# A change to a kernel

A Trainium2 kernel in raw Bass. Each change is traced through the code before it is run; then its result is given, and at the end why.

## The inputs

From the reference program:

~~~python
D_MODEL = 2048
BATCH = 1
SEQ = 512
DEPTH = 2
DEC_BATCH = 8
DEC_SEQ = 4
PAST_LEN = 1024
PAGE_SIZE = 128
N_A_LAYERS = DEPTH // 2
N_B_LAYERS = DEPTH - N_A_LAYERS
D_RNN = (D_MODEL * 5) // 4
LRU_BLOCK = 256
N_LRU_BLOCKS = D_RNN // LRU_BLOCK
CONV_W = 4
LRU_C = 8.0
HEAD_DIM = 128
N_HEADS = D_MODEL // HEAD_DIM
KV_HEADS = 4
GROUP = N_HEADS // KV_HEADS
ATT_WIDTH = N_HEADS * HEAD_DIM
KV_WIDTH = KV_HEADS * HEAD_DIM
Q_BLOCK = 128
LOGIT_BIAS_INIT = -8.0
EPS = 1e-6
kernel_name = "yoco_rglru_stickbreaking_step"
~~~

The reference program's inputs, by name, type and shape:

~~~text
x_prompt: float32 [1, 512, 2048]
x_sample: float32 [8, 4, 2048]
cache_k: float32 [80, 128, 4, 128]
cache_v: float32 [80, 128, 4, 128]
state_conv: float32 [8, 1, 3, 2560]
state_h: float32 [8, 1, 2560]
page_table: int32 [8, 8]
g_pre: float32 [2, 2048]
g_post: float32 [2, 2048]
a_w_in: float32 [1, 2048, 5120]
a_conv_w: float32 [1, 4, 2560]
a_conv_b: float32 [1, 2560]
a_w_r: float32 [1, 10, 256, 256]
a_b_r: float32 [1, 2560]
a_w_i: float32 [1, 10, 256, 256]
a_b_i: float32 [1, 2560]
a_lambda: float32 [1, 2560]
a_w_out: float32 [1, 2560, 2048]
kv_norm: float32 [2048]
w_k: float32 [2048, 512]
w_v: float32 [2048, 512]
b_w_in: float32 [1, 2048, 4096]
b_logit: float32 [1, 16]
b_w_out: float32 [1, 2048, 2048]
~~~

## The kernel

This version passes the check below. Parts that the changes do not touch are left out, as marked.

~~~python
from contextlib import ExitStack
import concourse.bass as bass
from concourse import mybir
F32 = mybir.dt.float32
F32R = mybir.dt.float32r
I32 = mybir.dt.int32
ALU = mybir.AluOpType
ACT = mybir.ActivationFunctionType
P = 128
D = 2048
KD = D // P
SEQ = 512
NB, NT = 8, 4
NS = NB * NT
TOK = SEQ + NS
HALF = TOK // 2
RNN = 2560
KR = RNN // P
BLK = 256
NBLK = RNN // BLK
CW = 4
SW = CW - 1
LRU_C = 8.0
DH = 128
NH, NKV, GRP = 16, 4, 4
KVW = NKV * DH
PAGE = 128
NPAGE = 8
EPS = 1e-6
SCALE = DH ** -0.5
UT = 8
ROW_CW, ROW_CB, ROW_BR, ROW_BI, ROW_LAM, ROW_SC, ROW_SH = 0, 4, 5, 6, 7, 8, 8 + NB * SW
CROWS = ROW_SH + NB
ST_CP, ST_HP, ST_CS, ST_HS = 0, SW, SW + 1, SW + 1 + NB * SW
SCOLS = ST_HS + NB
# ... lines 36 to 42 left out
E0 = D0 + 2 * (2 * NKV + 2 * NH)
# ... lines 44 to 46 left out
SE0 = SD0 + 2 * NKV + 2 * NH
STEPS_A = 2 + 2 + 2 + 2 * 4 + 2 * 3
STEPS_D = 4 * GRP + 1
class Steps:
    def __init__(self, eng, sem):
        self.eng, self.sem, self.origin, self.local = eng, sem, 0, 0
    def done(self, ins):
        ins.then_inc(self.sem, 1)
        self.local += 1
        self.eng.wait_ge(self.sem, self.origin + self.local)
    def loop(self, i, first, per):
        self.start, self.per = self.origin + self.local, per
        self.origin, self.local = (i - first) * per + self.start, 0
    def leave(self, rounds):
        assert self.local == self.per, self.local
        self.origin, self.local = self.start + rounds * self.per, 0
def build(nc, a, out):
    ctx = ExitStack()
    with ctx:
        def sem(name):
            return ctx.enter_context(nc.semaphore(name))
        base = (nc.sbuf_base + 31) // 32 * 32 if isinstance(nc.sbuf_base, int) else 0
        at = [base]
        def sb(name, shape, dt=F32, offset=None):
            size = 4
            for n in shape[1:]:
                size *= n
            if offset is None:
                offset = at[0]
                at[0] += (size + 31) // 32 * 32
            return nc.alloc_sbuf_tensor_at(name, list(shape), dt, offset=offset), offset
        U, U_AT = sb("U", [P, 40, TOK], F32R)
        Y, Y_AT = sb("Y", [P, KR, TOK])
        raw, _ = sb("raw", [P, 2, UT, P])
        WS, _ = sb("WS", [P, 2, 2, UT, P], F32R)
        GW, GW_AT = sb("GW", [P, 2, 2, BLK])
        GWS, GWS_AT = sb("GWS", [P, 2, 2, 2, BLK], F32R)
        T, T_AT = sb("T", [P, 12, 572])
        RS, _ = sb("RS", [P, TOK])
        CH, _ = sb("CH", [P, KR, CROWS])
        C8, _ = sb("C8", [P, 2, KR])
        SM, _ = sb("SM", [P, 8, KR])
        GN, _ = sb("GN", [P, KD, 5])
        SO, _ = sb("SO", [P, KR, SCOLS])
        IDN, _ = sb("IDN", [P, P])
        ONE, _ = sb("ONE", [P, P])
# ... lines 93 to 106 stand in the diff
        grow, _ = sb("grow", [5, D], offset=U_AT + 32 * TOK * 4)
        srow, _ = sb("srow", [SCOLS, RNN], offset=GW_AT)
        PS = ctx.enter_context(nc.psum_tensor("PS", [P, 2, 2, 512], F32))
        Z = ctx.enter_context(nc.psum_tensor("Z", [P, 2, 2, 512], F32))
        xT = nc.dram_tensor("scratch_x", (KD, P, TOK), F32, kind="Internal").ap()
        x1T = nc.dram_tensor("scratch_x1", (KD, P, TOK), F32, kind="Internal").ap()
# ... lines 113 to 124 left out
        v_low = sem("v_low")
        kv_t = sem("kv_t")
        kv_t_out = sem("kv_t_out")
        k_stored = sem("k_stored")
        v_stored = sem("v_stored")
        q_high = sem("q_high")
        q_low = sem("q_low")
        sgb_ready = sem("sgb_ready")
        silu_done = sem("silu_done")
        qk_done = sem("qk_done")
        z_out = sem("z_out")
# ... lines 136 to 145 left out
        at_low = sem("at_low")
        pv_done = sem("pv_done")
        o_out = sem("o_out")
        y2_high = sem("y2_high")
        y2_low = sem("y2_low")
        y_sum = sem("y_sum")
# ... lines 152 to 176 stand in the diff
        unit_in = [sem("unit_in0"), sem("unit_in1")]
        w_high = sem("w_high")
        w_low = sem("w_low")
        unit_done = sem("unit_done")
        strip_out = sem("strip_out")
        ident = sem("ident")
# ... lines 183 to 210 left out
        y_low = sem("y_low")
        st_t = sem("st_t")
        st_out = sem("st_out")
        dve_step = sem("dve_step")
        act_step = sem("act_step")
        pool_step = sem("pool_step")
# ... lines 217 to 229 stand in the diff
            return PS[:, s % 2, :, 0:HALF]
        w_in_a = a["a_w_in"].rearrange("l (t p) n -> p (l t) n", p=P)
        w_out_a = a["a_w_out"].rearrange("l (t p) n -> p (l t) n", p=P)
        w_r = a["a_w_r"].rearrange("l g (t p) n -> (l g) p t n", p=P)
        w_i = a["a_w_i"].rearrange("l g (t p) n -> (l g) p t n", p=P)
        def y_slot(kt, part):
# ... lines 236 to 241 left out
        def _(sp):
            for t in range(4):
                sp.dma_start(xin[:, t, :], a["x_prompt"][0, t * P:(t + 1) * P, :]).then_inc(x_in[t], 16)
            sp.dma_start(xin[0:NS, 4, :], a["x_sample"].rearrange("b t d -> (b t) d")).then_inc(x_in[4], 16)
# ... lines 246 to 253 left out
            def load_unit(m, slot, src, tiles=UT, reused=True):
                if reused:
                    sp.wait_ge(w_low, m - 1)
                sp.dma_start(raw[:, slot, 0:tiles, :], src).then_inc(unit_in[slot], 16)
            def load_block(i, first):
                for s, col in enumerate((0, P, RNN, RNN + P)):
                    for u in range(2):
                        load_unit(i * 8 + 2 * s + u, u,
                                  w_in_a[:, u * UT:(u + 1) * UT, bass.ds(i * BLK + col, P)],
                                  reused=not first or s > 0)
                    if s == 0:
# ... lines 265 to 268 left out
                        sp.dma_start(GW[:, 0, :, :], w_r[bass.ds(i, 1)].rearrange("o p t n -> p (o t) n")).then_inc(gw_in, 16)
# ... lines 270 to 314 left out
            for o in range(KD):
                sp.wait_ge(x1_sum, o + 1)
                sp.dma_start(x1T[o], Y[:, o, :]).then_inc(x1_kept, 16)
# ... lines 318 to 323 left out
            sp.dma_start(conv_s.rearrange("b l w n -> (b l w) n"), srow[ST_CS:ST_CS + NB * SW, :]).then_inc(stored, 16)
            sp.dma_start(h_s.rearrange("b l n -> (b l) n"), srow[ST_HS:SCOLS, :]).then_inc(stored, 16)
            load_qg(0)
            with sp.Fori(1, NKV) as k:
                load_kv(k)
                load_qg(k)
            def load_pair_e(i, strips=(0, 1)):
                for s in strips:
                    for u in range(2):
                        load_unit(i * 4 + (E0 + 2 * s + u), u,
                                  w_out_b[:, u * UT:(u + 1) * UT, bass.ds(i * 2 * P + s * P, P)])
# ... lines 335 to 356 stand in the diff
            for o in range(KD):
                if o >= 4:
                    sp.wait_ge(y_sum, o - 3)
                else:
                    sp.wait_ge(d_out, 1)
                reload(x1T, True, o)
            y_p, y_s = out[0], out[1].rearrange("b t d -> (b t) d")
            for n in range(4):
                sp.wait_ge(yt_out, 4 * n + 4)
                sp.wait_ge(yt_out_s, 4 * n + 4)
                cols = slice(n * SEQ, (n + 1) * SEQ)
                sp.dma_start(y_p[0].rearrange("(t p) d -> p t d", p=P)[:, :, cols], YO[:, 0:4, cols]).then_inc(stored, 16)
                sp.dma_start(y_s[:, cols], YO[0:NS, 4, cols]).then_inc(stored, 16)
            sp.wait_ge(stored, 64 + 128)
            sp.wait_ge(k_stored, NKV * 32)
            sp.wait_ge(v_stored, NKV * 32)
        @block.gpsimd
        def _(pool):
            steps = Steps(pool, pool_step)
            steps.done(pool.memset(IDN[:], 0.0))
            pool.affine_select(out=IDN[:], in_=IDN[:], compare_op=ALU.not_equal, fill=1.0, base=0,
                               pattern=[[-1, P]], channel_multiplier=1).then_inc(ident, 1)
# ... lines 379 to 381 left out
            pool.affine_select(out=tri[:, 0], in_=tri[:, 0], compare_op=ALU.is_gt, fill=0.0, base=0,
                               pattern=[[-1, P]], channel_multiplier=1)
            steps.done(pool.affine_select(out=tri[:, 1], in_=tri[:, 1], compare_op=ALU.is_ge, fill=0.0, base=0,
                                          pattern=[[1, P]], channel_multiplier=-1))
            steps.done(pool.tensor_copy(TRI[:], tri))
# ... lines 387 to 392 stand in the diff
                g = GN[:, slot * UT:(slot + 1) * UT, gain:gain + 1].to_broadcast([P, UT, P])
                pool.tensor_tensor(raw[:, slot], raw[:, slot], g, ALU.mult).then_inc(w_fold, 1)
            def add_square(n, par, norm_no, first):
                pool.wait_ge(x_sq, n + 1)
                sq = T[:, 4 + par, 0:TOK]
                if first:
                    if norm_no:
                        pool.wait_ge(ms_done, norm_no)
                    ins = pool.tensor_copy(T[:, 6, 0:TOK], sq)
                else:
                    pool.wait_ge(sq_sum, n)
                    ins = pool.tensor_tensor(T[:, 6, 0:TOK], T[:, 6, 0:TOK], sq, ALU.add)
                ins.then_inc(sq_sum, 1)
# ... lines 406 to 418 left out
            def store_kv(k, which):
                tile, small, sem_, to, to_s = ((T[:, 9, 0:SEQ], T[0:NS, 11, 0:DH], k_stored, k_p, k_s),
                                               (T[:, 10, 0:SEQ], VST[0:NS, bass.ds(k * DH, DH)], v_stored, v_p, v_s))[which]
                pool.dma_start(to[0].rearrange("(t p) k d -> p t k d", p=P)[:, :, bass.ds(k, 1), :]
                               .rearrange("p t o d -> p t (o d)"), tile.rearrange("p (t d) -> p t d", t=4)).then_inc(sem_, 16)
                pool.dma_start(to_s.rearrange("b t k d -> (b t) k d")[:, bass.ds(k, 1), :]
# ... lines 425 to 431 left out
                        pool.wait_ge(kv_t_out, k * 2 + 2)
                    fold(k * 20, D0 + n, n % 2, G_PRE1)
                    if n == 8:
                        store_kv(k, 0)
                        store_kv(k, 1)
# ... lines 437 to 453 stand in the diff
                for n in range(2):
                    add_square(i * 2 + (3 * KD + n), n, 3, False)
        @block.tensor
        def _(pe):
            def three_pass(psum, w_hi, w_lo, x_hi, x_lo, first, last):
                pe.matmul(psum, w_hi, x_hi, start=first, stop=False)
                pe.matmul(psum, w_hi, x_lo, start=False, stop=False)
                return pe.matmul(psum, w_lo, x_hi, start=False, stop=last)
            def unit(m, slot, s, tiles, hi_of, lo_of, first, last, wait_tile=None, halfway=None):
                pe.wait_ge(w_low, m + 1)
                for c, kt in enumerate(tiles):
# ... lines 465 to 468 left out
                    for h in range(2):
                        cols = slice(h * HALF, (h + 1) * HALF)
                        ins = three_pass(PS[:, s % 2, h, 0:HALF], WS[:, slot, 0, c, :], WS[:, slot, 1, c, :],
                                         U[:, hi_of(kt), cols], U[:, lo_of(kt), cols],
                                         first and c == 0, last and c == len(tiles) - 1)
                ins.then_inc(unit_done, 1)
# ... lines 475 to 480 left out
            for t in range(KR):
                ins = pe.transpose(PS[:, 0, t // 10, (t % 10) * CROWS:(t % 10 + 1) * CROWS],
                                   prow[:, t * P:(t + 1) * P], IDN[0:CROWS, 0:CROWS])
            ins.then_inc(rows_t, 1)
            for t in range(KD):
                ins = pe.transpose(PS[:, 1, 0, t * 5:(t + 1) * 5], grow[:, t * P:(t + 1) * P], IDN[0:5, 0:5])
            ins.then_inc(rows_t, 1)
# ... lines 488 to 497 left out
            def norm_sums(k, acc):
                for h in range(2):
                    ins = pe.matmul(Z[:, 0, h, 0:HALF], ONE[:], acc[:, h * HALF:(h + 1) * HALF], start=True, stop=True)
                ins.then_inc(ms_done, 1)
            def block_a(i, first):
# ... lines 503 to 518 left out
                for o in range(2):
                    for g in range(2):
# ... lines 521 to 523 left out
                        for k in range(2):
                            for h in range(2):
                                cols = slice(h * HALF, (h + 1) * HALF)
                                ins = three_pass(Z[:, g, h, 0:HALF], GWS[:, 0, g, k, o * P:(o + 1) * P],
# ... lines 528 to 569 left out
            def later(k, g, s):
# ... lines 571 to 576 left out
                pe.matmul(later_sum[:, q0:SEQ], TRI[:, 0, :], U[:, 37, q0:SEQ], start=False, stop=s == 3,
                          skip_group_check=True).then_inc(later_done, 1)
            def rest(k, g, s):
# ... lines 580 to 582 left out
                pe.matmul(later_sum[:, q0:SEQ], TRI[:, 1, :], U[:, 37, q0:SEQ], start=False, stop=False,
                          skip_group_check=True).then_inc(rest_done, 1)
# ... lines 585 to 609 left out
            def pair(k, off, att=None, tail=None, turn=False, units=True, first=False):
                for s in range(4):
# ... lines 612 to 621 left out
                    if units:
                        if s % 2 == 0:
                            pe.wait_ge(strip_out, k * 10 + (SD0 + off // 2 + s // 2 - 1))
# ... lines 625 to 648 left out
                if whole:
                    pair(k + 1, 0, att=(k, 3), tail=(k, 2))
                    pair(k + 1, 4, tail=(k, 3), turn=True)
            with pe.Fori(0, NKV - 1) as k:
                group(k, True)
# ... lines 654 to 726 stand in the diff
                        pe.wait_ge(strip_out, i * 2 + (SE0 + s // 2 - 1))
                    def wait_tile(kt):
                        pe.wait_ge(y2_low, kt + 1)
                    unit(i * 4 + (E0 + s), s % 2, s // 2, range(s % 2 * UT, (s % 2 + 1) * UT), x_hi, x_lo,
                         s % 2 == 0, s % 2 == 1, wait_tile if first and s < 2 else None)
            pair_e(0, True)
            with pe.Fori(1, KD // 2) as i:
# ... lines 734 to 737 left out
            for o in range(KD):
# ... lines 739 to 744 left out
                pe.transpose(Z[0:NS, o % 2, 1, 0:P], Y[:, o, SEQ:TOK], IDN[:]).then_inc(yt_done, 1)
        @block.scalar
        def _(act):
            def high(m, slot, n, tiles=UT, before=True, folded=False):
                if before:
                    act.wait_ge(unit_done, m - 1)
                if folded:
                    act.wait_ge(w_fold, m + (1 - D0))
                else:
                    act.wait_ge(unit_in[slot], n * 16 + 16)
                nc.scalar.activation(WS[:, slot, 0, 0:tiles, :], raw[:, slot, 0:tiles, :], ACT.Copy).then_inc(w_high, 1)
# ... lines 756 to 761 left out
            nc.scalar.activation(SM[:, 1, :], SM[:, 0, :], ACT.Exp, scale=-1.0).then_inc(lam_abs, 1)
# ... lines 763 to 765 left out
            for f in range(KD):
                act.wait_ge(x_out, f + 1)
                nc.scalar.activation(U[:, f, :], T[:, f % 4, 0:TOK], ACT.Copy,
                                     scale=GN[:, f, G_PRE0:G_PRE0 + 1]).then_inc(x_high, 1)
# ... lines 770 to 774 left out
            def chain_decay(i):
# ... lines 776 to 778 left out
                for j in range(2):
                    nc.scalar.activation(T[:, 8 + j, 0:TOK], T[:, 4 + j, 0:TOK], ACT.Tanh,
                                         scale=C8[:, 1, bass.ds(i * 2 + j, 1)]).then_inc(decay, 1)
                for j in range(2):
                    nc.scalar.activation(T[:, 4 + j, 0:TOK], T[:, 4 + j, 0:TOK], ACT.Exp,
                                         scale=C8[:, 0, bass.ds(i * 2 + j, 1)]).then_inc(decay, 1)
# ... lines 785 to 899 left out
            def pair(k, off, g=None, att=None, tail=None, gate=None, turn=False, units=True, first=False, last=False):
                for s in range(4):
# ... lines 902 to 914 left out
                    before = (*att, s - 1) if att and s else (*tail, 3) if tail and s == 0 else None
# ... lines 916 to 925 left out
                    if turn and s in (1, 2):
                        turned(k, s - 1)
                        if s == 2:
                            act.wait_ge(kv_t_out, k * 2 + 2)
                            if not (isinstance(k, int) and k == 0):
                                act.wait_ge(pv_done, k * 16)
                            nc.scalar.activation(KVP[:, 2, :], T[:, 10, 0:SEQ], ACT.Copy).then_inc(v_high, 1)
                    if s == 3 and g is not None:
                        act.wait_ge(strip_out, k * 10 + (SD0 + 3 + 2 * g))
                        if not (isinstance(k, int) and k == 0 and g < 2):
                            act.wait_ge(qk_done, k * 16 + 4 * (g - 1))
                        nc.scalar.activation(U[:, 32 + 2 * (g % 2), 0:SEQ], T[:, 5, 0:SEQ], ACT.Copy).then_inc(q_high, 1)
                if units and g is None:
                    act.wait_ge(strip_out, k * 10 + (SD0 + 1))
# ... lines 940 to 943 left out
                    nc.scalar.activation(KVP[:, 0, :], T[:, 6, 0:SEQ], ACT.Copy).then_inc(k_high, 1)
            pair(0, 0, first=True)
            pair(0, 4, g=0, turn=True)
            def group(k, whole):
                pair(k, 8, g=1, att=(k, 0), gate=(k, 0))
                pair(k, 12, g=2, att=(k, 1), tail=(k, 0), gate=(k, 1))
                pair(k, 16, g=3, att=(k, 2), tail=(k, 1), gate=(k, 2), last=not whole)
# ... lines 951 to 953 left out
            with act.Fori(0, NKV - 1) as k:
                steps.loop(k, 0, 32)
                group(k, True)
            steps.leave(NKV - 1)
            group(NKV - 1, False)
            pair(0, 0, att=(NKV - 1, 3), tail=(NKV - 1, 2), gate=(NKV - 1, 3), units=False)
# ... lines 960 to 993 stand in the diff
            def pair_e(i, first, last):
                for s in range(4):
                    if not (first and s == 0) and not (last and s == 3):
                        high(i * 4 + (E0 + s + 1), (s + 1) % 2, i * 2 + (E0 + s + 1) // 2)
                    if s == 3:
                        act.wait_ge(strip_out, i * 2 + (SE0 + 1))
                        square(i * 2 + 3 * KD, 0, y_one(Y[:, bass.ds(i * 2, 1), :]))
                act.wait_ge(strip_out, i * 2 + (SE0 + 2))
                square(i * 2 + (3 * KD + 1), 1, y_one(Y[:, bass.ds(i * 2 + 1, 1), :]))
            pair_e(0, True, False)
            with act.Fori(1, KD // 2 - 1) as i:
# ... lines 1005 to 1007 left out
            for o in range(KD):
                act.wait_ge(yt_done, o + 1)
                nc.scalar.activation(YO[:, 0:4, o * P:(o + 1) * P], Z[:, o % 2, 0, :].rearrange("p (t n) -> p t n", t=4),
                                     ACT.Copy).then_inc(yt_out, 1)
        @block.vector
        def _(dve):
            steps = Steps(dve, dve_step)
            V = nc.vector
            def low(m, slot, tiles=UT):
                dve.wait_ge(w_high, m + 1)
                V.tensor_tensor(WS[:, slot, 1, 0:tiles, :], raw[:, slot, 0:tiles, :],
                                WS[:, slot, 0, 0:tiles, :].bitcast(F32), ALU.subtract).then_inc(w_low, 1)
# ... lines 1020 to 1026 left out
            V.tensor_copy(GN[:], PS[:, 1, 0, 0:5 * KD].rearrange("p (t c) -> p t c", c=5)).then_inc(rows_c, 1)
# ... lines 1028 to 1261 left out
            def pair(k, off, g=None, att=None, tail=None, gate=None, turn=False, units=True, first=False):
                for s in range(4):
                    before = (*att, s - 1) if att and s else (*tail, 3) if tail and s == 0 else None
# ... lines 1265 to 1287 left out
                    if s == 2 and units:
# ... lines 1289 to 1295 left out
                        else:
# ... lines 1297 to 1299 left out
                            V.tensor_tensor(qs, PS[:, 0, 1, SEQ - HALF:HALF].rearrange("p (b t) -> p b t", t=NT),
                                            RS[:, SEQ:TOK].rearrange("p (b t) -> p b t", t=NT), ALU.mult).then_inc(strip_out, 1)
                    if s == 3 and g is not None and units:
                        dve.wait_ge(q_high, k * GRP + (g + 1))
                        V.tensor_tensor(U[:, 33 + 2 * (g % 2), 0:SEQ], T[:, 5, 0:SEQ],
                                        U[:, 32 + 2 * (g % 2), 0:SEQ].bitcast(F32), ALU.subtract).then_inc(q_low, 1)
                    if s == 3 and turn:
                        dve.wait_ge(v_high, k + 1)
                        V.tensor_tensor(KVP[:, 3, :], T[:, 10, 0:SEQ], KVP[:, 2, :].bitcast(F32), ALU.subtract).then_inc(v_low, 1)
                if units:
                    dve.wait_ge(unit_done, k * 20 + (D0 + off + 4))
                    to = T[:, 7, 0:TOK] if g is None else y_one(Y[:, bass.ds(k * GRP + g, 1), :])
                    V.tensor_tensor(halves(to), PS[:, 1, :, 0:HALF], halves(RS[:]), ALU.mult).then_inc(strip_out, 1)
                    if g is None:
                        dve.wait_ge(k_high, k + 1)
                        V.tensor_tensor(KVP[:, 1, :], T[:, 6, 0:SEQ], KVP[:, 0, :].bitcast(F32), ALU.subtract).then_inc(k_low, 1)
# ... lines 1316 to 1327 left out
            with dve.Fori(0, NKV - 1) as k:
                steps.loop(k, 0, STEPS_D)
                group(k, True)
            steps.leave(NKV - 1)
            group(NKV - 1, False)
            pair(0, 0, att=(NKV - 1, 3), tail=(NKV - 1, 2), gate=(NKV - 1, 3), units=False)
            last_head = (NKV - 1, 3)
# ... lines 1335 to 1391 stand in the diff
                V.tensor_tensor(U[:, KD + o, :], Y[:, o, :], U[:, o, :].bitcast(F32), ALU.subtract).then_inc(y2_low, 1)
            def pair_e(i, first, last):
                for s in range(4):
                    if not (first and s == 0) and not (last and s == 3):
                        low(i * 4 + (E0 + s + 1), (s + 1) % 2)
                    if s == 2:
                        out_tile(i * 2, i * 4 + (E0 + 2), 0, 0)
                out_tile(i * 2, i * 4 + (E0 + 4), 1, 1)
            pair_e(0, True, False)
            with dve.Fori(1, KD // 2 - 1) as i:
# ... lines 1402 to 1404 left out
            def sample_rows(o):
                dve.wait_ge(yt_done, o + 1)
                V.tensor_copy(YO[0:NS, 4, o * P:(o + 1) * P], Z[0:NS, o % 2, 1, 0:P]).then_inc(yt_out_s, 1)
# ... lines 1408 to 1417 left out
def kernel(**inputs):
# ... lines 1419 to 1423 left out
    arrays, ins = {}, {}
    for name in _INS:
        x = _np.ascontiguousarray(inputs[name])
        arrays[f"in_{name}_dram"] = x
        ins[name] = nc.dram_tensor(f"in_{name}_dram", x.shape, _mybir.dt.from_np(x.dtype), kind="ExternalInput").ap()
# ... lines 1429 to 1433 left out
~~~

## The check

Each version is built for the chip and then run in the instruction-level simulator with its race detector on. The run must end, and the outputs must be finite and agree with the reference within bounds. A version can fail by a data race, a semaphore race, a deadlock, NaN or inf, wrong values, a read of memory that it has not written, or a refusal by the build. The simulator fills memory that was never written with NaN and refuses most reads of bytes that still belong to an earlier tile.

## Change 1, to the kernel above

~~~diff
--- before.py
+++ after.py
@@ -93,14 +93,16 @@
         TRI, _ = sb("TRI", [P, 2, P], F32R)
         MSK, _ = sb("MSK", [P, 2 * P])
         BIAS, _ = sb("BIAS", [P, NH])
-        QS, _ = sb("QS", [P, NH * NS])
+        QS, _ = sb("QS", [P, NH * NS + GRP * NT])
         KST, _ = sb("KST", [P, NKV, NS])
         VST, _ = sb("VST", [P, KVW])
         PT, _ = sb("PT", [1, NB * NPAGE], I32)
         KVP, _ = sb("KVP", [P, 4, SEQ], F32R, offset=GWS_AT)
         KPG, _ = sb("KPG", [P, 2, NB, KVW], offset=U_AT)
         VPG, _ = sb("VPG", [P, 2, NB, KVW], offset=U_AT + 2 * NB * KVW * 4)
-        KPT, _ = sb("KPT", [P, 4, KVW], offset=U_AT + 4 * NB * KVW * 4)
+        KPT, _ = sb("KPT", [P, 4, KVW], offset=Y_AT + KD * TOK * 4)
+        SPARE, _ = sb("SPARE", [P, 2, SEQ], offset=U_AT + 4 * NB * KVW * 4)
+        WPT, _ = sb("WPT", [P, 2, SEQ], offset=GW_AT)
         YO, _ = sb("YO", [P, 5, D], offset=U_AT)
         xin, _ = sb("xin", [P, 5, D], offset=Y_AT)
         prow, _ = sb("prow", [CROWS, RNN], offset=GW_AT)
@@ -152,25 +154,29 @@
         yt_done = sem("yt_done")
         yt_out = sem("yt_out")
         yt_out_s = sem("yt_out_s")
-        keys_in = [sem("keys_in0"), sem("keys_in1")]
-        values_in = [sem("values_in0"), sem("values_in1")]
+        keys_in = [[sem(f"keys_in{n}{h}") for h in range(2)] for n in range(2)]
+        values_in = [[sem(f"values_in{n}{h}") for h in range(2)] for n in range(2)]
         kp_t = sem("kp_t")
         kp_even = sem("kp_even")
         kp_odd = sem("kp_odd")
         kp_used = sem("kp_used")
         d_mask = sem("d_mask")
+        d_cleared = sem("d_cleared")
+        d_rows = sem("d_rows")
+        d_rows_t = sem("d_rows_t")
+        d_consts = sem("d_consts")
         d_z = sem("d_z")
         d_zout = sem("d_zout")
         d_l = sem("d_l")
-        d_sp = sem("d_sp")
-        d_high = sem("d_high")
-        d_low = sem("d_low")
-        d_later = sem("d_later")
+        d_scan = sem("d_scan")
         d_arg = sem("d_arg")
-        d_rest = sem("d_rest")
         d_exp = sem("d_exp")
         d_at = sem("d_at")
-        d_values_done = sem("d_values_done")
+        d_wt = sem("d_wt")
+        d_wt_out = sem("d_wt_out")
+        d_pv = sem("d_pv")
+        d_sums = [sem("d_sums0"), sem("d_sums1")]
+        d_turned = sem("d_turned")
         d_out = sem("d_out")
         x_in = [sem(f"x_in{t}") for t in range(5)]
         rows_in = sem("rows_in")
@@ -217,13 +223,25 @@
         stored = sem("stored")
         assert at[0] <= nc.sbuf_usable_end
         block = ctx.enter_context(nc.Block())
-        QR = NKV * GRP * NT
-        def d_columns(tile):
-            return tile.rearrange("p (k b x) -> p k b x", k=NKV, b=NB)
-        def d_weights(rows):
-            return T[0:rows, 4, 0:SEQ].rearrange("p (b k x) -> p k b x", k=NKV, b=NB)
-        def d_bank(b):
-            return PS[:, b % 4 // 2, b % 2, :]
+        QW = 32
+        NHALF = 2 * NPAGE
+        KT, SC, WT, OS = PS[:, 0], PS[:, 1], Z[:, 0], Z[:, 1]
+        DZ = (T[:, 5, 0:SEQ], T[:, 6, 0:SEQ])
+        DL = (T[:, 7, 0:SEQ], T[:, 9, 0:SEQ])
+        DI = (T[:, 10, 0:SEQ], T[:, 11, 0:SEQ])
+        DW = (T[:, 0, 0:SEQ], T[:, 1, 0:SEQ])
+        OE = (T[:, 2, 0:SEQ], T[:, 3, 0:SEQ])
+        RUN = SPARE[:, 0, :]
+        WNEW = SPARE[:, 1, 0:NB * (NS + NT)]
+        ROWS = SPARE[0:1 + NT, 1, 3 * P:4 * P]
+        new_z, new_l, new_sp, new_rest, new_later, new_arg, new_w = (T[:, 8, n * NS:(n + 1) * NS] for n in range(7))
+        new_sum = T[:, 8, 7 * NS:7 * NS + NB]
+        LBIAS = SM[:, 0, 0:1]
+        LATER = SM[:, 0, 1:1 + NT]
+        def by_sequence(tile, n):
+            return tile.rearrange("p (b x) -> p b x", b=n)
+        def query(k, b):
+            return QS[:, k * P + b * GRP * NT:k * P + b * GRP * NT + QW]
         def halves(ap):
             return ap.rearrange("p (a n) -> p a n", a=2)
         def strip_psum(s):
@@ -335,22 +353,32 @@
             load_pair_e(0, (0,))
             sp.wait_ge(pt_in, 16)
             sp.wait_ge(unit_done, E0)
-            def load_pages(n, slot, pages, cache, arrived, free=None):
-                for b in range(NB):
-                    page = sp.value_load(PT[0:1, bass.ds(n * -1 + (b * NPAGE + NPAGE), 1)], min_val=0,
+            def load_pages(n, h, pages, cache, arrived):
+                for b in range(h * NB // 2, (h + 1) * NB // 2):
+                    page = sp.value_load(PT[0:1, b * NPAGE + NPAGE - n:b * NPAGE + NPAGE - n + 1], min_val=0,
                                          max_val=cache.shape[0] - 1)
-                    if b == 0 and free:
-                        sp.wait_ge(*free)
-                    sp.dma_start(pages[:, slot, b, :], cache[bass.ds(page, 1)].rearrange("o s k d -> s (o k d)"))\
-                        .then_inc(arrived[slot], 16)
-            def load_step(n, slot, reused):
-                load_pages(n, slot, KPG, a["cache_k"], keys_in, (kp_t, n * 8 - 16) if reused else None)
-                load_pages(n, slot, VPG, a["cache_v"], values_in, (d_values_done, n - 1) if reused else None)
-            load_step(1, 1, False)
-            load_step(2, 0, False)
-            with sp.Fori(1, NPAGE // 2) as i:
-                load_step(i * 2 + 1, 1, True)
-                load_step(i * 2 + 2, 0, True)
+                    sp.dma_start(pages[:, n % 2, b, :], cache[bass.ds(page, 1)].rearrange("o s k d -> s (o k d)"))\
+                        .then_inc(arrived[n % 2][h], 16)
+            def load_keys(n, h):
+                if n > 2:
+                    sp.wait_ge(kp_t, 8 * (n - 3) + 4 * h + 4)
+                load_pages(n, h, KPG, a["cache_k"], keys_in)
+            def load_values(n, h):
+                if n > 2:
+                    sp.wait_ge(d_pv, 2 * (n - 3) + h + 3)
+                load_pages(n, h, VPG, a["cache_v"], values_in)
+            for n in range(1, 3):
+                for h in range(2):
+                    load_keys(n, h)
+            for n in range(1, 3):
+                for h in range(2):
+                    load_values(n, h)
+            for n in range(3, NPAGE + 3):
+                for h in range(2):
+                    if n <= NPAGE:
+                        load_keys(n, h)
+                    if n > 4:
+                        load_values(n - 2, h)
             load_pair_e(0, (1,))
             with sp.Fori(1, KD // 2) as i:
                 load_pair_e(i)
@@ -387,6 +415,7 @@
             steps.done(pool.memset(MSK[:], 1.0))
             steps.done(pool.affine_select(out=MSK[:], in_=MSK[:], compare_op=ALU.is_gt, fill=0.0, base=-P,
                                           pattern=[[1, 2 * P]], channel_multiplier=-1))
+            pool.memset(QS[:, NH * NS:], 0.0)
             pool.memset(VST[:], 0.0).then_inc(masks, 1)
             def fold(of, m, slot, gain):
                 pool.wait_ge(unit_in[slot], of * 8 + 16 * (m // 2 + 1))
@@ -437,17 +466,17 @@
             folds(0, True)
             with pool.Fori(1, NKV) as k:
                 folds(k, False)
-            pool.wait_ge(silu_done, NH)
-            pool.wait_ge(k_stored, NKV * 32)
-            m8 = T[0:NS, 7, 0:SEQ].rearrange("p (k b g t) -> p k b g t", k=NKV, b=NB, g=GRP)
-            pool.wait_ge(v_low, NKV)
-            steps.done(pool.memset(T[0:NS, 7, 0:SEQ], 1.0))
-            for k in range(NKV):
-                steps.done(pool.affine_select(out=m8[:, k], in_=m8[:, k], compare_op=ALU.is_gt, fill=0.0, base=0,
-                                              pattern=[[NT, NB], [0, GRP], [1, NT]], channel_multiplier=-1))
-                ins = pool.affine_select(out=m8[:, k], in_=m8[:, k], compare_op=ALU.is_ge, fill=0.0, base=0,
-                                         pattern=[[-NT, NB], [0, GRP], [0, NT]], channel_multiplier=1)
-            ins.then_inc(d_mask, 1)
+            pool.wait_ge(unit_done, E0)
+            steps.done(pool.memset(ROWS, 1.0))
+            pool.affine_select(out=ROWS.rearrange("p (x t) -> p x t", t=NT), in_=ROWS.rearrange("p (x t) -> p x t", t=NT),
+                               compare_op=ALU.is_gt, fill=0.0, base=1, pattern=[[0, P // NT], [1, NT]],
+                               channel_multiplier=-1).then_inc(d_mask, 1)
+            steps.done(pool.memset(RUN, 1.0))
+            pool.memset(by_sequence(RUN, 4)[:, :, PAGE - 1:PAGE], 0.0)
+            pool.memset(WNEW, 0.0)
+            pool.memset(WPT[:], 0.0).then_inc(d_cleared, 1)
+            pool.wait_ge(pv_done, NH * 4)
+            pool.wait_ge(q_low, NH)
             for n in range(2):
                 add_square(3 * KD + n, n, 3, n == 0)
             with pool.Fori(1, KD // 2) as i:
@@ -654,73 +683,93 @@
             group(NKV - 1, False)
             pair(0, 0, att=(NKV - 1, 3), tail=(NKV - 1, 2), units=False)
             pv(NKV - 1, 3, 3)
-            def d_later_keys(n):
-                pe.wait_ge(d_low, n + 1)
-                if not (isinstance(n, int) and n == 0):
-                    pe.wait_ge(d_arg, n)
-                    first = False
-                else:
+            def key_turn(c):
+                j, i = c // 4, c % 4
+                if i == 0:
+                    pe.wait_ge(keys_in[(j // 2 + 1) % 2][j % 2], 64 * (j // 4 + 1))
+                if c >= 2:
+                    pe.wait_ge(kp_odd if c % 2 else kp_even, c // 2)
+                for k in range(NKV):
+                    ins = pe.transpose(KT[:, c % 2, k * P:(k + 1) * P],
+                                       KPG[:, (j // 2 + 1) % 2, j % 2 * 4 + i, k * DH:(k + 1) * DH], IDN[:])
+                ins.then_inc(kp_t, 1)
+            def scores(c):
+                j, i = c // 4, c % 4
+                pe.wait_ge(kp_odd if c % 2 else kp_even, c // 2 + 1)
+                if i == 0:
+                    if j == 1:
+                        pe.wait_ge(d_consts, 1)
+                    else:
+                        pe.wait_ge(d_zout, max(j, 1))
+                for k in range(NKV):
+                    ins = pe.matmul(SC[k * QW:(k + 1) * QW, j % 2, i * P:(i + 1) * P], query(k, j % 2 * 4 + i),
+                                    KPT[:, c % 4, k * DH:(k + 1) * DH], start=True, stop=True)
+                ins.then_inc(kp_used, 1)
+            def half_scores(j):
+                for i in range(4):
+                    c = 4 * j + i
+                    if c == 0:
+                        key_turn(0)
+                        key_turn(1)
+                    if c + 2 < 4 * NHALF:
+                        key_turn(c + 2)
+                    scores(c)
+            def weights_turn(j):
+                h = j % 2
+                pe.wait_ge(d_exp, j + 2)
+                pe.wait_ge(d_wt_out, j + 1)
+                for i in range(4):
+                    ins = pe.transpose(WT[:, h, i * P:(i + 1) * P], DW[h][:, i * P:(i + 1) * P], IDN[:])
+                ins.then_inc(d_wt, 1)
+            def weigh(h, i, b, v, first, last):
+                for k in range(NKV):
+                    ins = pe.matmul(OS[k * QW:(k + 1) * QW, h, i * P:(i + 1) * P], WPT[:, h, i * P + k * QW:i * P + (k + 1) * QW],
+                                    v[:, k * DH:(k + 1) * DH], start=first and i == 0, stop=last and i == 3, skip_group_check=True)
+                return ins
+            def values(j):
+                h, slot = j % 2, (j // 2 + 1) % 2
+                pe.wait_ge(d_wt_out, j + 3)
+                pe.wait_ge(values_in[slot][h], 64 * (j // 4 + 1))
+                for i in range(4):
+                    ins = weigh(h, i, 4 * h + i, VPG[:, slot, 4 * h + i, :], False, j >= NHALF - 2)
+                ins.then_inc(d_pv, 1)
+            pe.wait_ge(strip_out, SE0)
+            pe.wait_ge(d_rows, 1)
+            pe.transpose(SC[:, 1, 0:1 + NT], ROWS, IDN[0:1 + NT, 0:1 + NT]).then_inc(d_rows_t, 1)
+            for b in range(NB):
+                for k in range(NKV):
+                    ins = pe.matmul(SC[k * QW:(k + 1) * QW, 0, b * NT:(b + 1) * NT], query(k, b), KST[:, k, b * NT:(b + 1) * NT],
+                                    start=True, stop=True)
+            ins.then_inc(d_z, 1)
+            for j in range(NHALF):
+                half_scores(j)
+                if j == 0:
+                    pe.wait_ge(d_at, 1)
+                    pe.wait_ge(z_out, 64)
+                    for b in range(NB):
+                        ins = pe.transpose(WT[0:NS, b // 4, b % 4 * P:(b % 4 + 1) * P], WNEW[:, b * NS:(b + 1) * NS], IDN[:])
+                    ins.then_inc(d_wt, 1)
+                if j == 1:
                     pe.wait_ge(arg_ready, 64)
-                    first = True
-                pe.matmul(later_sum, TRI[:, 0, :], KVP[:, 0, :], start=first, stop=False, skip_group_check=True)
-                pe.matmul(later_sum, TRI[:, 0, :], KVP[:, 1, :], start=False, stop=False, skip_group_check=True).then_inc(d_later, 1)
-            def d_rest_keys(n):
-                pe.wait_ge(d_arg, n + 1)
-                pe.matmul(later_sum, TRI[:, 1, :], KVP[:, 0, :], start=False, stop=False, skip_group_check=True)
-                pe.matmul(later_sum, TRI[:, 1, :], KVP[:, 1, :], start=False, stop=False, skip_group_check=True).then_inc(d_rest, 1)
-            def d_values(n, slot, pages=None):
-                if isinstance(n, int) and n == 0:
-                    pe.wait_ge(d_at, 1)
-                else:
-                    pe.wait_ge(d_exp, n + 1)
-                    pe.wait_ge(values_in[slot], pages)
-                fresh = isinstance(n, int) and n == 0
-                if fresh:
                     pe.wait_ge(o_out, NH)
-                for b in range(NB):
-                    v = VST[:, :] if fresh else VPG[:, slot, b, :]
-                    for k in range(NKV):
-                        cols = slice(b * QR + k * 16, b * QR + k * 16 + 16)
-                        ins = pe.matmul(o_sum[:, cols], v[:, k * DH:(k + 1) * DH], T[:, 4, cols],
-                                        start=fresh and b == 0 and k == 0, stop=False, skip_group_check=True)
-                ins.then_inc(d_values_done, 1)
-            def d_turn(n, slot, b, first):
-                if not (first and b < 4):
-                    pe.wait_ge(kp_odd if b % 2 else kp_even, n * 4 + (b // 2 - 5))
-                for k in range(NKV):
-                    ins = pe.transpose(d_bank(b)[:, k * P:(k + 1) * P], KPG[:, slot, b, k * DH:(k + 1) * DH], IDN[:])
-                ins.then_inc(kp_t, 1)
-            def d_step(n, slot, pages, before=None, first=False):
-                pe.wait_ge(keys_in[slot], pages)
-                if not first:
-                    pe.wait_ge(d_zout, n - 1)
-                else:
-                    pe.wait_ge(z_out, 64)
-                d_turn(n, slot, 0, first)
-                d_turn(n, slot, 1, first)
-                for b in range(NB):
-                    if b + 2 < NB:
-                        d_turn(n, slot, b + 2, first)
-                    pe.wait_ge(kp_odd if b % 2 else kp_even, n * 4 + (b // 2 - 3))
-                    for k in range(NKV):
-                        cols = slice(k * P + b * 16, k * P + b * 16 + 16)
-                        ins = pe.matmul(zs[:, slot, cols], KPT[:, b % 4, k * DH:(k + 1) * DH], QS[:, cols], start=True, stop=True)
-                    ins.then_inc(kp_used, 1)
-                d_values(n - 1, 1 - slot, before)
-                d_rest_keys(n - 1)
-                d_later_keys(n)
-            pe.wait_ge(strip_out, SE0)
-            for k in range(NKV):
-                ins = pe.matmul(zs[0:NS, 0, k * P:(k + 1) * P], KST[:, k, :], QS[:, k * P:(k + 1) * P], start=True, stop=True)
-            ins.then_inc(d_z, 1)
-            d_later_keys(0)
-            PAGES = 16 * NB
-            d_step(1, 1, PAGES, first=True)
-            with pe.Fori(1, NPAGE // 2) as i:
-                d_step(i * 2, 0, i * PAGES, i * PAGES)
-                d_step(i * 2 + 1, 1, i * PAGES + PAGES, i * PAGES)
-            d_step(NPAGE, 0, NPAGE // 2 * PAGES, NPAGE // 2 * PAGES)
-            d_values(NPAGE, 0, NPAGE // 2 * PAGES)
+                    pe.wait_ge(d_wt_out, 2)
+                    for h in range(2):
+                        for i in range(4):
+                            ins = weigh(h, i, 4 * h + i, VST, True, False)
+                        ins.then_inc(d_pv, 1)
+                if j >= 4:
+                    values(j - 4)
+                if j >= 3:
+                    weights_turn(j - 3)
+            for j in range(NHALF, NHALF + 4):
+                values(j - 4)
+                if j < NHALF + 3:
+                    weights_turn(j - 3)
+            for h in range(2):
+                pe.wait_ge(d_sums[h], 1)
+                for i in range(4):
+                    ins = pe.transpose(KT[:, h, i * P:(i + 1) * P], OE[h][:, i * P:(i + 1) * P], IDN[:])
+                ins.then_inc(d_turned, 1)
             def pair_e(i, first):
                 for s in range(4):
                     if s % 2 == 0:
@@ -960,34 +1009,54 @@
             exp_arg(NKV - 1, 3, 3)
             at_split(NKV - 1, 3, 3)
             high(E0 + 1, 1, (E0 + 1) // 2)
-            def d_exps(n, rows):
-                q = slice(0, SEQ)
-                act.wait_ge(d_zout, n + 1)
-                if not (isinstance(n, int) and n == 0):
-                    act.wait_ge(d_sp, n)
-                steps.done(nc.scalar.activation(T[0:rows, 1, q], T[0:rows, 0, q], ACT.Abs))
-                steps.done(nc.scalar.activation(T[0:rows, 1, q], T[0:rows, 1, q], ACT.Exp, scale=-1.0))
-                nc.scalar.activation(T[0:rows, 1, q], T[0:rows, 1, q], ACT.Ln, bias=1.0).then_inc(d_l, 1)
-                act.wait_ge(d_sp, n + 1)
-                if isinstance(n, int) and n == 0:
-                    act.wait_ge(pv_done, 64)
-                else:
-                    act.wait_ge(d_rest, n)
-                nc.scalar.activation(KVP[:, 0, :], T[:, 2, q], ACT.Copy).then_inc(d_high, 1)
-                act.wait_ge(d_arg, n + 1)
-                if not (isinstance(n, int) and n == 0):
-                    act.wait_ge(d_values_done, n)
-                nc.scalar.activation(d_weights(rows), d_columns(T[0:rows, 3, q]), ACT.Exp).then_inc(d_exp, 1)
-            d_exps(0, NS)
-            with act.Fori(1, NPAGE + 1) as n:
-                steps.loop(n, 1, 2)
-                for b in range(0, NB, 2):
-                    act.wait_ge(kp_t, n * 8 + (b - 7))
-                    if b >= 4:
-                        act.wait_ge(kp_used, n * 8 + (b - 11))
-                    nc.scalar.activation(KPT[:, b % 4, :], d_bank(b), ACT.Copy).then_inc(kp_even, 1)
-                d_exps(n, P)
-            steps.leave(NPAGE)
+            def key_copy(c):
+                act.wait_ge(kp_t, c + 1)
+                if c >= 4:
+                    act.wait_ge(kp_used, c - 3)
+                nc.scalar.activation(KPT[:, c % 4, :], KT[:, c % 2], ACT.Copy).then_inc(kp_even, 1)
+            def one_plus_exp(src, tile):
+                steps.done(nc.scalar.activation(tile, src, ACT.Abs))
+                steps.done(nc.scalar.activation(tile, tile, ACT.Exp, scale=-1.0))
+            def log_of(tile):
+                nc.scalar.activation(tile, tile, ACT.Ln, bias=1.0).then_inc(d_l, 1)
+            def weight_exp(j):
+                act.wait_ge(d_arg, j + 2)
+                if j >= 2:
+                    act.wait_ge(d_wt, j)
+                nc.scalar.activation(DW[j % 2], DZ[j % 2], ACT.Exp).then_inc(d_exp, 1)
+            def weight_copy(j):
+                act.wait_ge(d_wt, j + 2)
+                act.wait_ge(d_pv, j + 1)
+                nc.scalar.activation(WPT[:, j % 2, :], WT[:, j % 2], ACT.Copy).then_inc(d_wt_out, 1)
+            act.wait_ge(d_zout, 1)
+            one_plus_exp(new_z, new_l)
+            log_of(new_l)
+            for j in range(NHALF + 4):
+                if j < NHALF:
+                    key_copy(4 * j)
+                if j == 0:
+                    act.wait_ge(d_arg, 1)
+                    nc.scalar.activation(new_w, new_arg, ACT.Exp).then_inc(d_exp, 1)
+                if 1 <= j <= NHALF:
+                    act.wait_ge(d_zout, j + 1)
+                    if j >= 3:
+                        act.wait_ge(d_scan, j - 2)
+                    one_plus_exp(DZ[(j - 1) % 2], DL[(j - 1) % 2])
+                if j < NHALF:
+                    key_copy(4 * j + 2)
+                if 1 <= j <= NHALF:
+                    log_of(DL[(j - 1) % 2])
+                if j == 0:
+                    act.wait_ge(d_wt, 1)
+                    act.wait_ge(d_cleared, 1)
+                    for h in range(2):
+                        nc.scalar.activation(WPT[0:NS, h, :], WT[0:NS, h], ACT.Copy).then_inc(d_wt_out, 1)
+                if 2 <= j <= NHALF + 1:
+                    weight_exp(j - 2)
+                if 3 <= j <= NHALF + 2:
+                    weight_copy(j - 3)
+            act.wait_ge(d_pv, NHALF + 1)
+            nc.scalar.activation(OE[0], OS[:, 0], ACT.Copy).then_inc(d_sums[0], 1)
             act.wait_ge(d_out, 1)
             for o in range(KD):
                 nc.scalar.activation(U[:, o, :], Y[:, o, :], ACT.Copy).then_inc(y2_high, 1)
@@ -1335,57 +1404,80 @@
             exponent(*last_head, 3)
             mask_weights(*last_head, 3)
             at_rest(*last_head, 3)
-            V.memset(T[:, 2, 0:SEQ], 0.0)
-            dve.wait_ge(at_low, NH * 4)
-            steps.done(V.memset(T[:, 4, 0:SEQ], 0.0))
             low(E0 + 1, 1)
-            for k in range(NKV):
-                ins = V.tensor_copy(T[:, 6, k * P:(k + 1) * P].rearrange("p (b g t) -> p b g t", b=NB, g=GRP),
-                                    BIAS[:, k * GRP:(k + 1) * GRP].unsqueeze(1).unsqueeze(3).to_broadcast([P, NB, GRP, NT]))
-            steps.done(ins)
             head_out(*last_head)
-            def d_chain(n, par, rows):
-                q = slice(0, SEQ)
-                fresh = isinstance(n, int) and n == 0
-                if fresh:
-                    dve.wait_ge(d_z, 1)
-                else:
-                    dve.wait_ge(kp_used, n * 8)
-                    dve.wait_ge(d_l, n)
-                V.scalar_tensor_tensor(T[0:rows, 0, q], Z[0:rows, 0, par, :], SCALE, T[0:rows, 6, q],
-                                       ALU.mult, ALU.add).then_inc(d_zout, 1)
-                dve.wait_ge(d_l, n + 1)
-                steps.done(V.scalar_tensor_tensor(T[0:rows, 2, q], T[0:rows, 0, q], 0.0, T[0:rows, 1, q], ALU.max, ALU.add))
-                if fresh:
-                    steps.done(V.tensor_tensor(T[0:rows, 3, q], T[0:rows, 0, q], T[0:rows, 2, q], ALU.subtract))
-                    dve.wait_ge(d_mask, 1)
-                    V.tensor_tensor(T[0:rows, 2, q], T[0:rows, 2, q], T[0:rows, 7, q], ALU.mult).then_inc(d_sp, 1)
-                else:
-                    V.tensor_tensor(T[0:rows, 3, q], T[0:rows, 0, q], T[0:rows, 2, q], ALU.subtract).then_inc(d_sp, 1)
-                dve.wait_ge(d_high, n + 1)
-                V.tensor_tensor(KVP[:, 1, :], T[:, 2, q], KVP[:, 0, :].bitcast(F32), ALU.subtract).then_inc(d_low, 1)
-                dve.wait_ge(d_later, n + 1)
-                V.tensor_tensor(T[0:rows, 3, q], T[0:rows, 3, q], later_sum[0:rows, :], ALU.subtract).then_inc(d_arg, 1)
-                if fresh:
-                    dve.wait_ge(d_exp, 1)
-                    V.tensor_tensor(d_weights(rows), d_weights(rows), d_columns(T[0:rows, 7, q]), ALU.mult).then_inc(d_at, 1)
-            d_chain(0, 0, NS)
-            with dve.Fori(0, NPAGE // 2) as i:
-                steps.loop(i, 0, 2)
-                for m in (1, 2):
-                    n = i * 2 + m
-                    for b in range(1, NB, 2):
-                        dve.wait_ge(kp_t, n * 8 + (b - 7))
-                        if b >= 4:
-                            dve.wait_ge(kp_used, n * 8 + (b - 11))
-                        V.tensor_copy(KPT[:, b % 4, :], d_bank(b)).then_inc(kp_odd, 1)
-                    d_chain(n, m % 2, P)
-            steps.leave(NPAGE // 2)
-            dve.wait_ge(d_values_done, NPAGE + 1)
-            for k in range(NKV):
-                y = Y[:, k * GRP:(k + 1) * GRP, SEQ:TOK].rearrange("p g (b t) -> p g b t", t=NT)
-                o = o_sum.rearrange("p (b k g t) -> p k g b t", b=NB, k=NKV, g=GRP)[:, k]
-                ins = V.tensor_tensor(y, y, o, ALU.mult)
+            dve.wait_ge(d_mask, 1)
+            for n in range(2):
+                ins = V.tensor_copy(ROWS[0:1].rearrange("p (k n g t) -> p n k g t", k=NKV, n=2, g=GRP)[:, n],
+                                    BIAS[0:1, :].rearrange("p (k g) -> p k g", g=GRP).unsqueeze(3).to_broadcast([1, NKV, GRP, NT]))
+            ins.then_inc(d_rows, 1)
+            dve.wait_ge(d_rows_t, 1)
+            V.tensor_copy(SM[:, 0, 0:1 + NT], SC[:, 1, 0:1 + NT]).then_inc(d_consts, 1)
+            dve.wait_ge(d_consts, 1)
+            dve.wait_ge(d_z, 1)
+            V.tensor_scalar(new_z, SC[:, 0, 0:NS], SCALE, LBIAS, ALU.mult, ALU.add).then_inc(d_zout, 1)
+            def key_copy(c):
+                dve.wait_ge(kp_t, c + 1)
+                if c >= 4:
+                    dve.wait_ge(kp_used, c - 3)
+                V.tensor_copy(KPT[:, c % 4, :], KT[:, c % 2]).then_inc(kp_odd, 1)
+            def new_tokens():
+                earlier = LATER.unsqueeze(1).to_broadcast([P, NB, NT])
+                sp_, later_ = by_sequence(new_sp, NB), by_sequence(new_later, NB)
+                dve.wait_ge(d_zout, 1)
+                dve.wait_ge(d_l, 1)
+                steps.done(V.scalar_tensor_tensor(new_sp, new_z, 0.0, new_l, ALU.max, ALU.add))
+                V.memset(later_[:, :, NT - 1], 0.0)
+                steps.done(V.tensor_tensor(new_rest, new_z, new_sp, ALU.subtract))
+                steps.done(V.tensor_tensor(sp_, sp_, earlier, ALU.mult))
+                for t in range(NT - 2, -1, -1):
+                    steps.done(V.tensor_tensor(later_[:, :, t], later_[:, :, t + 1], sp_[:, :, t + 1], ALU.add))
+                V.tensor_tensor(new_sum, later_[:, :, 0], sp_[:, :, 0], ALU.add)
+                V.tensor_tensor(new_arg, new_rest, new_later, ALU.subtract).then_inc(d_arg, 1)
+            def new_weights():
+                earlier = LATER.unsqueeze(1).to_broadcast([P, NB, NT])
+                dve.wait_ge(d_exp, 1)
+                dve.wait_ge(d_cleared, 1)
+                V.tensor_tensor(by_sequence(WNEW, NB)[:, :, 0:NT], by_sequence(new_w, NB), earlier, ALU.mult).then_inc(d_at, 1)
+            def logits(j):
+                dve.wait_ge(kp_used, 4 * j + 4)
+                if j >= 2:
+                    dve.wait_ge(d_exp, j)
+                V.tensor_scalar(DZ[j % 2], SC[:, j % 2], SCALE, LBIAS, ALU.mult, ALU.add).then_inc(d_zout, 1)
+            def keep(j):
+                dve.wait_ge(d_zout, j + 2)
+                dve.wait_ge(d_l, j + 2)
+                steps.done(V.scalar_tensor_tensor(DL[j % 2], DZ[j % 2], 0.0, DL[j % 2], ALU.max, ALU.add))
+                last = by_sequence(DL[j % 2], 4)[:, :, PAGE - 1]
+                carry = new_sum[:, 4 * j:4 * j + 4] if j < 2 else by_sequence(DI[j % 2], 4)[:, :, 0]
+                steps.done(V.tensor_tensor(last, last, carry, ALU.add))
+            def run_sums(j):
+                V.tensor_tensor_scan(DI[j % 2][:, ::-1], RUN[:, ::-1], DL[j % 2][:, ::-1], 0.0, ALU.mult, ALU.add).then_inc(d_scan, 1)
+                dve.wait_ge(d_scan, j + 1)
+                V.tensor_tensor(DZ[j % 2], DZ[j % 2], DI[j % 2], ALU.subtract).then_inc(d_arg, 1)
+            new_tokens()
+            for j in range(NHALF + 2):
+                if j < NHALF:
+                    key_copy(4 * j + 1)
+                if j == 0:
+                    new_weights()
+                if 1 <= j <= NHALF:
+                    logits(j - 1)
+                if j >= 2:
+                    keep(j - 2)
+                if j < NHALF:
+                    key_copy(4 * j + 3)
+                if j >= 2:
+                    run_sums(j - 2)
+            dve.wait_ge(d_pv, NHALF + 2)
+            V.tensor_copy(OE[1], OS[:, 1]).then_inc(d_sums[1], 1)
+            for h in range(2):
+                dve.wait_ge(d_turned, h + 1)
+                for k in range(NKV):
+                    n0 = SEQ + 4 * h * NT
+                    y = Y[:, k * GRP:(k + 1) * GRP, n0:n0 + 4 * NT].rearrange("p g (b t) -> p g b t", t=NT)
+                    o = KT[:, h].rearrange("p (b k r) -> p k b r", b=4, k=NKV)[:, k, :, 0:GRP * NT]
+                    ins = V.tensor_tensor(y, y, o.rearrange("p b (g t) -> p g b t", t=NT), ALU.mult)
             ins.then_inc(d_out, 1)
             for o in range(KD):
                 dve.wait_ge(y2_high, o + 1)
~~~

### Trace

1. The hunks, in order.
 - Allocation: `QS` grows by 16 columns; `KPT` moves to `Y_AT + KD*TOK*4`; `SPARE` sits in U at byte 65536, `WPT` at `GW_AT`.
 - Semaphores: keys and values split by half; `d_rows`, `d_scan`, `d_wt`, `d_pv`, `d_sums` and others are new.
 - Views: KT = PS banks 0,1; SC = PS banks 2,3; WT = `Z[:,0]`; OS = `Z[:,1]`. DZ = T5,T6; DL = T7,T9; DI = T10,T11; DW = T0,T1; OE = T2,T3; new-token scratch in T8.
 - SP: page loads unrolled by half.
 - Pool: clears the QS tail; builds ROWS, RUN, WNEW and WPT; drops waits on `silu_done`, `k_stored`, `v_low`.
 - PE, Act and DVE: decode attention rewritten over 16 halves.

2. Space. U slots are 2176 bytes, so SPARE covers 65536..69632, ending exactly at slot 32. `pool.wait_ge(unit_done, E0)` precedes its first write, after the D units have read U. KPT is 8192 bytes in Y slots 16..19 (8704 bytes). WPT is 4096 bytes, the size of GW. The last query, k=3 b=7, is columns 496..528 of 528. All fit.

3. Constants. ROWS is partitions 0..4 of `SPARE[:,1,384:512]`; WNEW is columns 0..287, so they are disjoint. The select keeps `1 - p + t > 0`; for row p=1+s that is t > s, the old mask's strict order. Row 0 becomes the bias, laid out (k n g t), matching 32 query rows per kv head. `d_mask`, `d_rows`, `d_rows_t`, `d_consts` form a chain. WNEW at stride 36, cut at stride 32, puts sequence b's weights on rows 4b..4b+3 after transposing, which are VST's rows. 36*7+4 = 256, inside the cut.

4. Can the PSUM groups lose sums? `start=first and i == 0` clears one bank and quadrant before the other columns are written. The Trainium skill's PSUM page says a clear bit makes a later write overwrite, so i=1..3 overwrite, then every page adds. Each k has its own quadrant and each h its own bank. Scores are single start/stop matmuls. Closed.

5. PSUM banks. `scores(0)` overwrites SC bank 2 after `d_zout` 1, when new_z has been read. j=1 waits for `d_consts`; j=2 needs `d_zout` 2, posted by `logits(0)`. KT bank c%2 waits for copy c-2: c=2 needs `kp_even` 1. WT first waits `z_out` 64; OS waits `arg_ready` 64 and `o_out` NH. At the end Act reads OS bank 0 at `d_pv` 17, after values(14), while PE writes bank 1. Closed.

6. Counts. `d_wt` is 1 for new tokens and j+2 for half j; `d_wt_out` is 2, then j+3; `d_pv` is 2, then j+3. `weight_copy(0)` wants `d_pv` 1, the new-token use of WPT half 0. `weights_turn(2)` wants `d_wt_out` 3, posted by copy 0. `weight_exp(2)` wants `d_wt` 2, posted by turn 0. `logits(2)` wants `d_exp` 2, posted by exp 0. Act's DL write for half 2 wants `d_scan` 1. All match.

7. Deadlock? PE half 0 needs `kp_even` 2 and `kp_odd` 2. Act reaches `key_copy(2)` after `d_arg` 1, which DVE posts before its first copy, fed by Act's earlier `log_of`. DVE reaches `key_copy(3)` after `d_exp` 1. In half j=8, PE's values(4) needs page 3, loaded after `kp_t` 24 and `d_pv` 4, both posted by earlier halves. Value page 8 half 0 waits for `d_pv` 13, from values(10) at PE trip 14. No cycle appears.

8. Scan. RUN is 0 at column 127 of each page, and the reversed scan starts there with DL plus carry. DI is therefore the inclusive later sum, and z - DI is z - softplus - later. The carry for j is column 0 of DI from j-2, the same sequences. Values come out right, and each same-engine dependence has a wait.

9. T slots under new names: who used T9, T10 and T11 last? `store_kv` reads `T[:, 9, 0:SEQ]` and `T[0:NS, 11, 0:DH]` under `k_stored`, and `T[:, 10, 0:SEQ]` under `v_stored`, by Pool-issued DMA. The last issue is k=3, at n == 8 of `folds(3)`. Completion brings the semaphores to NKV*32 = 128.

10. Are those DMA reads ordered before the new writes? Act writes T9 in `one_plus_exp(DZ[1], DL[1])`, behind `d_zout` 3. DVE writes T10 in `run_sums(0)` and T11 in `run_sums(1)`, behind `d_zout` and `d_l`. None of these comes from a DMA completion. The old Pool code had `pool.wait_ge(k_stored, NKV * 32)` ahead of `d_mask`, which DVE awaited; the change deletes it, and T9..T11 were not written by the old decode code. The new Pool waits before `d_mask` and `d_cleared` are only `unit_done, E0`. `pv_done` and `q_low` come afterwards, and neither counts the stores.

11. Could another wait cover it? The printed full-count waits on `k_stored` and `v_stored` are SP's, at the end of the kernel. Reuse of T9 and T10 for the next head group would naturally want k*32, at most 96 for k=3, and `group(NKV - 1, False)` has no later turn. Lines 785 to 899 and 1028 to 1261 are left out and could hold a full count; no printed line does. Issuing the DMA earlier on Pool gives nothing: the DMA page of the Trainium skill makes the completion semaphore the only ordering.

12. Other slots. Other engines' reads of T5 and T6 are covered by DVE's earlier `q_high` and `v_high` waits. T0..T3 reloads wait for `d_out`, after OE is transposed. T8's earlier users are partly in left-out lines.

13. Weighing. Arithmetic, counts, banks and queue order hold. The fault found is the group-3 store DMAs reading T9, T10 and T11 with nothing printed ordering them before the Act and DVE writes. The stores would normally finish long before, so values would survive, but an ordering-based race detector should report the pair. The forecast is a data race, with some doubt from the hidden lines.

Verdict before the run: it fails with a data race (chance of passing: 36 in 100).

### Result

The version failed with a data race.

~~~text
RaceCondition: Single-core race (core 0)
WRITE(T_55) without proper synchronization with prior op READ(T_55) that updates k_stored to 112, but this WRITE only waited on k_stored >= 96. The prior op is SDMA packets on SWDGE queue 0 (qPoolDynamic) engines 0,1,2,3,4,5,6,7,8,9,10,11,12,13,14,15 (#12 on engine 0).
Prior Instruction I-2737 :  PL DMACopy out=[dt.float32@out_4_dram_set:R[Pool_tmp_2735][[512, 128], [65536, 4], [1, 128]], R64[Pool_bcreg1_lo:Pool_bcreg1_hi]] in=[dt.float32@T_55_set+5148:[[6864, 128], [128, 4], [1, 128]], R64[Pool_bcreg1_lo:Pool_bcreg1_hi]] queue=qPoolDynamic mode=Copy oob_is_err=True cce_op=AluOpType.bypass single_packet=False ant_dge_precooked=False  update:S[k_stored]+=16
Current Instruction I-10425 : ACT Activation wait:S[d_zout]>=3 out=[dt.float32@T_55_set+5148:[[6864, 128], [1, 512]]] in=[dt.float32@T_55_set+3432:[[6864, 128], [1, 512]], 0, 1, 0] func=ActivationFunctionType.Abs  update:S[act_step]++1
~~~

## Trying a fix

Steps 9 to 11 found this: I-2737 is the last T9 store, raising `k_stored` to 112, while I-10425, Act's write into `DL[1]`, holds 96. Both full counts, 128, before Act writes T9 and DVE writes T10 and T11 would be a repair; direct waits on the writers suffice.

~~~diff
--- before.py
+++ after.py
@@ -1029,4 +1029,5 @@
                 act.wait_ge(d_pv, j + 1)
                 nc.scalar.activation(WPT[:, j % 2, :], WT[:, j % 2], ACT.Copy).then_inc(d_wt_out, 1)
+            act.wait_ge(k_stored, NKV * 32)
             act.wait_ge(d_zout, 1)
             one_plus_exp(new_z, new_l)
@@ -1457,4 +1458,6 @@
                 V.tensor_tensor(DZ[j % 2], DZ[j % 2], DI[j % 2], ALU.subtract).then_inc(d_arg, 1)
             new_tokens()
+            dve.wait_ge(k_stored, NKV * 32)
+            dve.wait_ge(v_stored, NKV * 32)
             for j in range(NHALF + 2):
                 if j < NHALF:
~~~

Each semaphore gets 32 per head group, so 128 arrives only when every store has completed. Act then writes T9, and DVE writes T10 and T11, after those reads. The stores are issued inside `folds(3)`, before any Pool work of the decode part, so no cycle forms. The remaining risk is a second race that the first one hid, in the reuse of T8, `GW` or the last Y slots, whose earlier users stand partly in left-out lines. Chance of passing: 77 in 100.

The patched version passed the check.

The run confirms that the patched version passes; it was not run on a chip. The patch cures the fault. All three waits stand earlier than the first write at trip 2, so the overlap of late stores with the new-token exponent on Act and the first key copies on DVE is given up. Waits on Pool before the memset that raises `d_cleared` would also do. No run tested the DVE hunk alone.

## Why change 1 failed

The rule is the Trainium skill's DMA page: only the full completion count shows that a DMA is done. Before the change the decode code as printed left these three slots alone, so the stores needed no order against it. A chip could store overwritten keys; no chip was run.

The trace in hindsight. Steps 9 to 11 decided it. Step 11 rested partly on left-out lines, and the result settles that doubt for `k_stored` on T9; T10 under `v_stored`, and T11, are not separately shown by the message or by the patched version.

One step is false. Step 7 says values(4) needs page 3 "loaded after `kp_t` 24 and `d_pv` 4". values(4) is half 0: the load follows `load_keys(5, 0)`, which waits for `kp_t` 20, and itself waits for `d_pv` 3. The figures 24 and 4 belong to half 1. The absence of a deadlock is unaffected.

To carry over. When a change puts new tiles over slots that an outgoing DMA may still read, check that a wait for the full count, the last group included, precedes the first new write, whether or not the change deletes a wait on that DMA's semaphore.
